# Two-layer transformer trunk with modulated norms, token mixing and routed experts

A Trainium2 kernel in raw Bass, and a series of changes to it. Each change is traced through the code, then its result is given.

The kernel runs 512 tokens of 1024 channels through two layers, each made of a modulated norm, a token mixer (attention with a gated convolution, then window pooling) and 16 routed experts. Every engine has its own instruction stream, and named semaphores with counted waits order them; Pool loads the modulation columns, gathers expert rows into `xg` and scatters results into `y_dram`. PE multiplies and transposes into PSUM, while Act and the DVE empty PSUM and do the norms, softmax and gating. When an expert has more than 128 tokens, an overflow branch makes 3 rounds over the 16 experts with one 128-slot buffer. In that branch `ov_idx`, `ov_xg`, `ov_y` and `ov_out` pass each trip from engine to engine, and `ov_link` orders the DVE's own dependent instructions.

## The inputs

The reference program's inputs, by name, type and shape:

~~~text
x: float32 [1, 512, 1024]
c: float32 [1, 1024]
w_ada: float32 [2, 1024, 6144]
b_ada: float32 [2, 6144]
norm_mix: float32 [2, 1024]
norm_ffn: float32 [2, 1024]
w_in: float32 [1, 1024, 2304]
w_out: float32 [1, 1024, 1024]
sinks: float32 [1, 8]
conv_w: float32 [1, 3, 512]
w_pool: float32 [1, 4, 256, 256]
pool_scale: float32 [1, 1024]
w_router: float32 [1024, 16]
b_router: float32 [16]
w_gate: float32 [2, 16, 1024, 256]
w_up: float32 [2, 16, 1024, 256]
w_down: float32 [2, 16, 256, 1024]
norm_final: float32 [1024]
~~~

## The kernel

This version passes the check below. Parts that the changes do not touch are left out, as marked.

~~~python
from contextlib import ExitStack
import concourse.bass as bass
from concourse import mybir
F32 = mybir.dt.float32
BF16 = mybir.dt.bfloat16
I32 = mybir.dt.int32
U32 = mybir.dt.uint32
ALU = mybir.AluOpType
ACT = mybir.ActivationFunctionType
AX = mybir.AxisListType
P = 128
SEQ, D = 512, 1024
T = SEQ // P
KD = D // P
LAYERS = 2
EPS = 1e-6
MODW = 6 * D
AC = 384
NCH = MODW // AC
N_FIRST = 6
IN_W = 2304
HD, HEADS, KVH = 64, 8, 2
GH = HEADS // KVH
AW = HEADS * HD
K0, V0, B0, C0, X0 = AW, AW + 128, AW + 256, AW + 256 + 512, AW + 256 + 1024
CC = 4
E, EG, EPG, FF = 16, 4, 4, 256
NSLOT = 4
FAR = 4096.0
HEAD_AT = [[kv * GH + 2 * (g % 2) + g // 2 for g in range(GH)] for kv in range(KVH)]
ATT_U = T * KVH
ROUNDS = SEQ // P - 1
C_ID, C_BEF, C_DIST, C_SLOT, C_ONE, C_INV, C_TOK, C_JLT, C_FST, C_END = (
    0, 128, 256, 512, 640, 768, 784, 792, 808, 812)
def trunk(nc, x, c, w_ada, b_ada, norm_mix, norm_ffn, w_in, w_out, sinks, conv_w, w_pool, pool_scale,
          w_router, b_router, w_gate, w_up, w_down, norm_final, consts, out, mod_dram, xhat_dram, y_dram):
    ctx = ExitStack()
    with ctx:
        ctx.enter_context(nc.allow_non_contiguous_dma(reason="vectors of 1024 channels, 128k + p at partition p"))
        def sb(name, shape, dt=F32):
            return ctx.enter_context(nc.sbuf_tensor(name, shape, dt))
        def sem(name):
            return ctx.enter_context(nc.semaphore(name))
# ... lines 44 to 50 left out
        SLOT = 3 * KD * FF
        ring = sb("ring", [P, 3 * SLOT])
        win = ring[:, 0:KD * IN_W].rearrange("p (k n) -> p k n", k=KD)
        def wslot(j):
            return ring[:, j * SLOT:(j + 1) * SLOT] if j < 3 else xu[:, 0:SLOT]
        def w_gu(j):
            return wslot(j)[:, 0:2 * KD * FF].rearrange("p (a k f) -> p a k f", a=2, k=KD)
        def w_dn(j):
            return wslot(j)[:, 2 * KD * FF:SLOT].rearrange("p (a d) -> p a d", a=2)
# ... lines 60 to 68 left out
        WORK = 42 * 256
        work = sb("work", [P, WORK])
        at = [0]
        def take(n):
            at[0] += n
            assert at[0] <= WORK, at[0]
            return work[:, at[0] - n:at[0]]
# ... lines 76 to 100 left out
        onehot_ov = yrow[:, 1, 0:T * P // 2].bitcast(BF16).rearrange("p (t s) -> p t s", t=T)
        onehot = yrow.rearrange("p b d -> p (b d)").bitcast(BF16).rearrange(
            "p (b t e s) -> p b t e s", b=2, t=T, e=EPG)
        small = xgT.rearrange("p b k s -> p (b k s)")
# ... lines 105 to 113 left out
        craw = sb("craw", [P, KD])
        modc = sb("modc", [P, 4, 2, KD])
        normc = sb("normc", [P, 4, KD])
        scl = sb("scl", [P, 4, KD])
        wr = sb("wr", [P, KD, E])
        brb = sb("brb", [P, E])
        snk = sb("snk", [P, 2, HEADS])
        cvw = sb("cvw", [P, 3, CC])
        eps = sb("eps", [P, 1])
        ss = sb("ss", [P, T])
        rstd = sb("rstd", [P, T])
        sm = sb("sm", [P, 2, 6, GH])
        flag = sb("flag", [P, LAYERS], I32)
        maxn = sb("maxn", [P, LAYERS])
        psA = ctx.enter_context(nc.psum_tensor("psA", [P, 1024], F32))
        ps2 = ctx.enter_context(nc.psum_tensor("ps2", [P, 512], F32))
        ps3 = ctx.enter_context(nc.psum_tensor("ps3", [P, 512], F32))
        ps4 = ctx.enter_context(nc.psum_tensor("ps4", [P, 512], F32))
        ps5 = ctx.enter_context(nc.psum_tensor("ps5", [P, 512], F32))
        psY = ctx.enter_context(nc.psum_tensor("psY", [P, 1024], F32))
# ... lines 134 to 136 left out
        x_in = sem("x_in")
        c_in, small_in, psc_in = sem("c_in"), sem("small_in"), sem("psc_in")
        eps_ready = sem("eps_ready")
        ada_in = [sem(f"ada_in{b}") for b in range(2)]
        win_in = [sem(f"win_in{b}") for b in range(2)]
        wout_in = sem("wout_in")
        wpool_in = sem("wpool_in")
        gu_in = [sem(f"gu_in{j}") for j in range(NSLOT)]
        dn_in = [sem(f"dn_in{j}") for j in range(NSLOT)]
        cond_ready = sem("cond_ready")
        mac_step = sem("mac_step")
        ada_mac = sem("ada_mac")
        ada_sum = sem("ada_sum")
        row_copied = sem("row_copied")
        mod_stored = [sem(f"mod_stored{b}") for b in range(2)]
        modc_in = [sem(f"modc_in{s}") for s in range(4)]
        gbc_in = sem("gbc_in")
        scl_ready = sem("scl_ready")
        sq_done = sem("sq_done")
        std_done = sem("std_done")
        xhat_ready = sem("xhat_ready")
        xhat_stored = sem("xhat_stored")
        uT_banked = sem("uT_banked")
        uT_act, uT_dve = sem("uT_act"), sem("uT_dve")
        h_ready = sem("h_ready")
        link_dve = sem("link_dve")
        link_act = sem("link_act")
        proj_ready = sem("proj_ready")
        kswap_in = sem("kswap_in")
        proj_act, proj_dve = sem("proj_act"), sem("proj_dve")
        scores_ready, scores_read = sem("scores_ready"), sem("scores_read")
        negmax_ready, exp_done = sem("negmax_ready"), sem("exp_done")
# ... lines 169 to 176 left out
        flag_ready = sem("flag_ready")
        xg_clear = sem("xg_clear")
        xg_in = [sem(f"xg_in{j}") for j in range(4)]
        xT_banked, xT_act, xT_dve = sem("xT_banked"), sem("xT_act"), sem("xT_dve")
# ... lines 181 to 188 left out
        ov_oh = [sem(f"ov_oh{l}") for l in range(LAYERS)]
        ov_link = [sem(f"ov_link{l}") for l in range(LAYERS)]
        ov_tab = [sem(f"ov_tab{l}") for l in range(LAYERS)]
        ov_idx = [sem(f"ov_idx{l}") for l in range(LAYERS)]
        ov_xg = [sem(f"ov_xg{l}") for l in range(LAYERS)]
        ov_xb = [sem(f"ov_xb{l}") for l in range(LAYERS)]
        ov_xT = [sem(f"ov_xT{l}") for l in range(LAYERS)]
# ... lines 196 to 203 left out
        N_SMALL = 11
        PROJ = [("q", i) for i in range(4)] + [("k", 0), ("v", 0)] + [(n, i) for i in range(CC) for n in "cxb"]
        ACT_SIDE = {"q", "k", "v", "c"}
        act_before = [sum(n in ACT_SIDE for n, _ in PROJ[:m]) for m in range(len(PROJ) + 1)]
        BESIDE = [([6], [7]), ([8], []), ([9], [10]), ([11], []), ([12], [13]), ([14], []), ([15], [16]), ([17], []),
                  ([], [])]
        def mod_waits(eng, n):
            for q in (n, n - 1):
                eng.wait_ge(mod_stored[q % 2], 16 * (q // 2 + 1))
        def loop_experts(eng, body, last=E):
            with eng.Fori(0, E // 4 - 1) as i:
                for j in range(4):
                    body(4 * i + j, j, i)
            for j in range(4):
                if E - 4 + j < last:
                    body(E - 4 + j, j, E // 4 - 1)
# ... lines 220 to 239 left out
        def _(sp):
            def load_ada(n):
                b = n % 2
                if isinstance(n, int):
                    if n >= 2:
                        sp.wait_ge(ada_mac, n - 1)
                        sp.wait_ge(ada_sum, n - 1)
                    l, q = n // NCH, n % NCH
                    src = w_ada[l, :, q * AC:(q + 1) * AC].rearrange("(p k) n -> p k n", k=KD)
                    row = b_ada[l:l + 1, q * AC:(q + 1) * AC]
                    sp.dma_start(adaw[:, b], src).then_inc(ada_in[b], 16)
                    sp.dma_start(brow[0:1, b, :], row).then_inc(ada_in[b], 16)
            def load_ada_1(q, b):
                src = w_ada[1, :, bass.ds(q * AC, AC)].rearrange("(p k) n -> p k n", k=KD)
                row = b_ada[1:2, bass.ds(q * AC, AC)]
                if not isinstance(q, int):
                    sp.lower_ap_dma(src)
                    sp.lower_ap_dma(row)
                sp.wait_ge(ada_sum, NCH + q - 1)
                sp.dma_start(adaw[:, b], src).then_inc(ada_in[b], 16)
                sp.dma_start(brow[0:1, b, :], row).then_inc(ada_in[b], 16)
            def load_expert(l, e, j):
# ... lines 262 to 279 left out
            sp.wait_ge(proj_ready, len(PROJ))
            sp.wait_ge(proj_dve, len(PROJ) - act_before[-1])
            sp.dma_start(wo_conv, w_out[0, AW:, :].rearrange("(c p) n -> p c n", p=P)).then_inc(wout_in, 16)
            sp.dma_start(wo_att, w_out[0, 0:AW, :].rearrange("(c p) n -> p c n", p=P)).then_inc(wout_in, 16)
            for e in range(3):
                load_expert(0, e, e)
            for l in range(LAYERS):
# ... lines 287 to 308 left out
                for t in range(T):
                    for a in range(2):
                        sp.dma_start(ycomb[:, t, a, :], y_dram[l][a * SEQ + t * P:a * SEQ + (t + 1) * P, :]
                                     ).then_inc(y_in[t], 16)
                if l == 0:
                    for e in range(3):
                        load_expert(1, e, e)
            for t in range(T):
                sp.wait_ge(out_ready, t + 1)
                sp.dma_start(out[0, t * P:(t + 1) * P, :], xhat[:, t, :]).then_inc(out_stored, 16)
            sp.wait_ge(out_stored, 16 * T)
        @block.gpsimd
        def _(pool):
            def load_cols(s, last_chunk):
                l, half = s // 2, s % 2
                mod_waits(pool, l * NCH + last_chunk)
                off = 3 * half * D
                for a in range(2):
                    src = mod_dram[l, off + a * D:off + (a + 1) * D]
                    src = src.rearrange("(k p) -> p k", p=P) if s == 2 else src.rearrange("(p k) -> p k", k=KD)
                    pool.dma_start(modc[:, s, a, :], src).then_inc(modc_in[s], 16)
            def load_gate(l, half):
                off = (3 * half + 2) * D
                mod_waits(pool, l * NCH + ((off + D - 1) // AC))
                pool.dma_start(gbc[:, :], mod_dram[l:l + 1, off:off + D].partition_broadcast(P)
                               .rearrange("p a d -> p (a d)")).then_inc(gbc_in, 16)
            load_cols(0, N_FIRST - 1)
            load_gate(0, 0)
            for u in range(ATT_U):
                b = u // KVH
                pool.wait_ge(rden_ready, u + 1)
                lo = 0 if b else P
                part = prob[:, u % 2, :, lo:]
                pool.tensor_tensor(part, part, sm[:, u % 2, 4, :].unsqueeze(2).broadcast_to([P, GH, 256 - lo]),
                                   ALU.mult).then_inc(prob_ready, 1)
            for l in range(LAYERS):
                load_cols(2 * l + 1, (5 * D - 1) // AC)
                pool.wait_ge(h_ready, (2 * l + 1) * T)
                load_gate(l, 1)
                pool.memset(xg[:, :, :], 0.0).then_inc(xg_clear, 1)
                pool.wait_ge(xg_clear, l + 1)
                pool.wait_ge(xhat_stored, 16 * T * (l + 1))
                def scatter(e):
                    pool.wait_ge(y_ready, l * E + e + 1)
                    pool.indirect_dma_start(
                        out=y_dram[l], out_offset=bass.IndirectOffsetOnAxis(dst_i[:, e:e + 1], 0),
                        in_=yrow[:, e % 2, :], in_offset=None, bounds_check=2 * SEQ - 1, oob_is_err=False
                    ).then_inc(y_out[e % 2], 16)
                for e in range(E):
                    if e % EPG == 0:
                        pool.wait_ge(table_ready, l * EG + e // EPG + 1)
                    if e >= 4:
                        pool.wait_ge(xT_banked, l * E + e - 3)
                    pool.indirect_dma_start(
                        out=xg[:, e % 4, :], out_offset=None, in_=xhat_dram[l],
                        in_offset=bass.IndirectOffsetOnAxis(tok_i[:, e:e + 1], 0),
                        bounds_check=SEQ - 1, oob_is_err=False).then_inc(xg_in[e % 4], 16)
                    if e >= 3:
                        scatter(e - 3)
                for e in range(E - 3, E):
                    scatter(e)
                for j in range(2):
                    pool.wait_ge(y_out[j], 16 * (E // 2) * (l + 1))
                pool.wait_ge(flag_ready, l + 1)
                most = pool.value_load(flag[0:1, l:l + 1], min_val=0, max_val=SEQ)
                bound, zero = pool.alloc_register(f"bound{l}"), pool.to_reg(0)
                with pool.If(most > P):
                    with pool.Fori(0, ROUNDS * E) as n:
                        pool.wait_ge(ov_idx[l], n + 1)
                        pool.reg_add(bound, zero, SEQ - 1)
                        pool.indirect_dma_start(
                            out=xg[:, 0, :], out_offset=None, in_=xhat_dram[l],
                            in_offset=bass.IndirectOffsetOnAxis(ovtok[:, 0:1], 0),
                            bounds_check=bound, oob_is_err=False).then_inc(ov_xg[l], 16)
                        pool.wait_ge(ov_y[l], n + 1)
                        pool.reg_add(bound, zero, 2 * SEQ - 1)
                        pool.indirect_dma_start(
                            out=y_dram[l], out_offset=bass.IndirectOffsetOnAxis(ovdst[:, 0:1], 0),
                            in_=yrow[:, 0, :], in_offset=None, bounds_check=bound, oob_is_err=False
                        ).then_inc(ov_out[l], 16)
                for t in range(T):
                    pool.wait_ge(y_in[t], 32 * (l + 1))
                    pool.tensor_tensor(ycomb[:, t, 0, :], ycomb[:, t, 0, :], ycomb[:, t, 1, :], ALU.add
                                       ).then_inc(y_summed, 1)
                if l == 0:
                    load_cols(2, N_FIRST - 1)
                    load_gate(1, 0)
                    pool.wait_ge(h_ready, 2 * T)
                    pool.dma_start(psc, pool_scale.partition_broadcast(P).rearrange("p a d -> p (a d)")
                                   ).then_inc(psc_in, 16)
            pool.dma_start(gbc[:, :], norm_final.rearrange("(a d) -> a d", a=1).partition_broadcast(P)
                           .rearrange("p a d -> p (a d)")).then_inc(gbc_in, 16)
        @block.scalar
        def _(act):
            alink = [0]
            def link(ins):
                alink[0] += 1
                ins.then_inc(link_act, 1)
                act.wait_ge(link_act, alink[0])
            act.dma_start(craw[:, :], c[0].rearrange("(p k) -> p k", k=KD)).then_inc(c_in, 16)
            act.dma_start(cst[:, :], consts).then_inc(const_in, 16)
            for t in range(T):
                act.dma_start(h[:, t, :], x[0, t * P:(t + 1) * P, :]).then_inc(x_in, 16)
            for s in range(4):
                src = (norm_ffn if s % 2 else norm_mix)[s // 2]
                src = src.rearrange("(k p) -> p k", p=P) if s == 2 else src.rearrange("(p k) -> p k", k=KD)
                act.dma_start(normc[:, s, :], src).then_inc(small_in, 16)
            act.dma_start(wr[:, :, :], w_router.rearrange("(p k) e -> p k e", k=KD)).then_inc(small_in, 16)
            act.dma_start(brb[:, :], b_router.rearrange("(a e) -> a e", a=1).partition_broadcast(P)
                          .rearrange("p a e -> p (a e)")).then_inc(small_in, 16)
            for kv in range(KVH):
                for odd in range(2):
                    src = sinks[:, kv * GH + odd:(kv + 1) * GH:2].partition_broadcast(P).rearrange("p a e -> p (a e)")
                    act.dma_start(snk[:, 0, kv * GH + 2 * odd:kv * GH + 2 * odd + 2], src).then_inc(small_in, 16)
            act.dma_start(cvw[:, :, :], conv_w[0].rearrange("j (c p) -> p j c", p=P)).then_inc(small_in, 16)
            wsrc = w_in[0].rearrange("(p k) n -> p k n", k=KD)
            act.dma_start(win[:, :, 0:B0], wsrc[:, :, 0:B0]).then_inc(win_in[0], 16)
            act.dma_start(win[:, :, B0:IN_W], wsrc[:, :, B0:IN_W]).then_inc(win_in[1], 16)
            act.wait_ge(c_in, 16)
            act.activation(cond[:, :], craw[:, :], ACT.Silu).then_inc(cond_ready, 1)
            def ada_row(n, b, sent):
                act.wait_ge(ada_sum, n + 1)
                act.wait_ge(mod_stored[b], 16 * sent)
                act.activation(mrow[0:1, b, :], ps5[0:1, 0:AC], ACT.Copy).then_inc(row_copied, 1)
            def ada_store(n, b, dst):
                act.wait_ge(row_copied, n + 1)
                act.dma_start(dst, mrow[0:1, b, :]).then_inc(mod_stored[b], 16)
            def ada_out(n):
                l, q = n // NCH, n % NCH
                ada_row(n, n % 2, n // 2)
                ada_store(n, n % 2, mod_dram[l:l + 1, q * AC:(q + 1) * AC])
            def norm(s):
                for t in range(T):
                    if s == 0:
                        act.wait_ge(x_in, 16 * T)
                    else:
                        act.wait_ge(h_ready, (s - 1) * T + t + 1)
                    link(act.activation(junk, h[:, t, :], ACT.Square, accum_out=ss[:, t:t + 1]))
                act.wait_ge(eps_ready, 1)
                act.activation(rstd[:, :], ss[:, :], ACT.Sqrt, bias=eps[:, 0:1], scale=1.0 / D).then_inc(std_done, 1)
            def spread(s):
                for k in range(0, KD, 2):
                    if k == 0:
                        act.wait_ge(scl_ready, s + 1)
                    act.wait_ge(uT_banked, KD * s + k + 1)
                    act.activation(uT[:, k, :], psA[:, 0:512], ACT.Identity, scale=scl[:, s, k:k + 1],
                                   bias=modc[:, s, 0, k:k + 1]).then_inc(uT_act, 1)
            for n in range(N_FIRST):
                ada_out(n)
            norm(0)
            spread(0)
            def empty(m):
                name, i = PROJ[m]
                if name not in ACT_SIDE:
                    return
                act.wait_ge(proj_ready, m + 1)
                bank = psY[:, (m % 2) * 512:(m % 2 + 1) * 512]
                if name == "q":
                    dst = qT[:, i, :]
                elif name == "k":
                    dst = kT
                elif name == "v":
                    dst = vtok.rearrange("p t n -> p (t n)")
                else:
                    dst = cuT[:, i, :]
                act.activation(dst, bank, ACT.Copy).then_inc(proj_act, 1)
                if name == "k":
                    act.wait_ge(proj_act, act_before[m + 1])
                    act.dma_start(kswap[HD:P], kT[0:HD]).then_inc(kswap_in, 16)
                    act.dma_start(kswap[0:HD], kT[HD:P]).then_inc(kswap_in, 16)
            def exps(u):
                b, pb = u // KVH, u % 2
                act.wait_ge(negmax_ready, u + 1)
                lo = 0 if b else P
                for g in range(GH):
                    act.activation(prob[:, pb, g, lo:], prob[:, pb, g, lo:], ACT.Exp, scale=HD ** -0.5,
                                   bias=sm[:, pb, 1, g:g + 1], accum_out=sm[:, pb, 2, g:g + 1])
                act.activation(sm[:, pb, 3, :], sm[:, pb, 5, :], ACT.Exp).then_inc(exp_done, 1)
            def empty_probT(u):
                b = u // KVH
                act.wait_ge(probT_banked, u + 1)
                if u:
                    act.wait_ge(att_banked, u)
                if b:
                    act.activation(probT[:, 0, :], ps2[:, :], ACT.Copy)
                act.activation(probT[:, 1, :], ps3[:, :], ACT.Copy).then_inc(probT_ready, 1)
            def empty_att(b):
                act.wait_ge(att_banked, KVH * (b + 1))
                act.activation(attnT[:, :, b * P:(b + 1) * P], ps4[:, :].rearrange("p (c s) -> p c s", c=4),
                               ACT.Copy).then_inc(att_ready, 1)
# ... lines 499 to 501 left out
            for u in range(ATT_U + 1):
# ... lines 503 to 508 left out
                for m in BESIDE[u][1]:
                    empty(m)
                if u and u % KVH == 0:
                    empty_att(u // KVH - 1)
                if u < 4:
                    ada_out(12 + u)
            def expert_loop(l):
                def xT_half(e, j, i):
                    act.wait_ge(xT_banked, l * E + e + 1)
                    for k in range(KD // 2):
                        ins = act.activation(xgT[:, j % 2, k, :], psA[:, k * P:(k + 1) * P], ACT.Identity,
                                             scale=scl[:, 2 * l + 1, k:k + 1], bias=modc[:, 2 * l + 1, 0, k:k + 1])
                    ins.then_inc(xT_act, 1)
                def silu(e, j, i):
                    act.wait_ge(gu_done, l * E + e + 1)
                    act.activation(sil[:, j % 2, :], gu_ps[j % 2][:, 0:FF], ACT.Silu).then_inc(sil_ready, 1)
# ... lines 525 to 545 left out
                with act.If(most > P):
                    with act.Fori(0, ROUNDS * E) as n:
                        act.wait_ge(ov_xb[l], n + 1)
                        for k in range(KD):
                            ins = act.activation(xgT[:, 0, k, :], psA[:, k * P:(k + 1) * P], ACT.Identity,
                                                 scale=scl[:, 2 * l + 1, k:k + 1],
                                                 bias=modc[:, 2 * l + 1, 0, k:k + 1])
                        ins.then_inc(ov_xT[l], 1)
                        act.wait_ge(ov_gu[l], n + 1)
# ... lines 555 to 569 left out
        def _(dve):
            dlink = [0]
            def link(ins):
                dlink[0] += 1
                ins.then_inc(link_dve, 1)
                dve.wait_ge(link_dve, dlink[0])
            def ada_mul(n, b, used):
# ... lines 577 to 579 left out
                for k in range(KD):
                    part = acc[:, b, k % 2, :]
                    if k < 2:
                        ins = dve.tensor_scalar(part, adaw[:, b, k, :], cond[:, k:k + 1], None, ALU.mult)
                    else:
                        dve.wait_ge(mac_step, n * (KD - 2) + k - 1)
                        ins = dve.scalar_tensor_tensor(part, adaw[:, b, k, :], cond[:, k:k + 1], part,
                                                       ALU.mult, ALU.add)
                    if k < KD - 2:
                        ins.then_inc(mac_step, 1)
                    elif k == KD - 1:
                        ins.then_inc(ada_mac, 1)
            def norm(s):
                dve.wait_ge(std_done, s + 1)
                link(dve.reciprocal(rstd[:, :], rstd[:, :]))
                for t in range(T):
                    dve.tensor_scalar(xhat[:, t, :], h[:, t, :], rstd[:, t:t + 1], None, ALU.mult
                                      ).then_inc(xhat_ready, 1)
            def spread(s):
                dve.wait_ge(modc_in[s], 32)
                dve.scalar_tensor_tensor(scl[:, s, :], modc[:, s, 1, :], 1.0, normc[:, s, :], ALU.add, ALU.mult
                                         ).then_inc(scl_ready, 1)
                dve.wait_ge(scl_ready, s + 1)
                for k in range(1, KD, 2):
                    dve.wait_ge(uT_banked, KD * s + k + 1)
                    dve.tensor_scalar(uT[:, k, :], psA[:, 512:1024], scl[:, s, k:k + 1], modc[:, s, 0, k:k + 1],
                                      ALU.mult, ALU.add).then_inc(uT_dve, 1)
            def mix_in(l, t):
                dve.wait_ge(mix_banked, l * T + t + 1)
                link(dve.tensor_tensor(mixt[:, t % 2, :], pair[t % 2][:, :], gbc[:, :], ALU.mult))
                dve.tensor_tensor(h[:, t, :], h[:, t, :], mixt[:, t % 2, :], ALU.add).then_inc(h_ready, 1)
            def ffn_in(l, t):
                dve.wait_ge(y_summed, l * T + t + 1)
                dve.tensor_tensor(h[:, t, :], h[:, t, :], ycomb[:, t, 0, :], ALU.add).then_inc(h_ready, 1)
            dve.memset(eps[:, :], EPS).then_inc(eps_ready, 1)
# ... lines 615 to 618 left out
            norm(0)
            dve.wait_ge(small_in, 16 * N_SMALL)
            spread(0)
            link(dve.tensor_scalar(snk[:, 1, :], snk[:, 0, :], HD ** 0.5, None, ALU.mult))
            def empty(m):
                name, i = PROJ[m]
# ... lines 625 to 628 left out
                if name == "x":
                    dve.wait_ge(proj_act, act_before[m])
                    ins = dve.tensor_tensor(cuT[:, i, :], cuT[:, i, :], bank, ALU.mult)
                    ins.then_inc(proj_dve, 1)
                    dve.wait_ge(proj_dve, m - act_before[m] + 1)
                    link(dve.tensor_scalar(convT[:, i, :], cuT[:, i, :], cvw[:, 2, i:i + 1], None, ALU.mult))
                    for back in (1, 2):
                        link(dve.scalar_tensor_tensor(convT[:, i, back:], cuT[:, i, 0:SEQ - back],
                                                      cvw[:, 2 - back, i:i + 1], convT[:, i, back:],
                                                      ALU.mult, ALU.add))
                else:
                    dve.tensor_tensor(convT[:, i, :], convT[:, i, :], bank, ALU.mult).then_inc(proj_dve, 1)
            def soften(u):
                b, kv, pb = u // KVH, u % KVH, u % 2
                lo = 0 if b else P
                dve.wait_ge(scores_ready, u + 1)
                if u >= 2:
                    dve.wait_ge(probT_banked, u - 1)
                for g in range(GH):
                    slope = 2.0 ** (-8.0 * (HEAD_AT[kv][g] + 1) / HEADS)
                    ins = dve.scalar_tensor_tensor(prob[:, pb, g, lo:], cst[:, C_DIST + lo:C_DIST + 256],
                                                   -slope * HD ** 0.5, psA[:, g * 256 + lo:(g + 1) * 256],
# ... lines 651 to 658 left out
            def divide(u):
                pb = u % 2
                dve.wait_ge(exp_done, u + 1)
                link(dve.tensor_tensor(sm[:, pb, 2, :], sm[:, pb, 2, :], sm[:, pb, 3, :], ALU.add))
                dve.reciprocal(sm[:, pb, 4, :], sm[:, pb, 2, :]).then_inc(rden_ready, 1)
# ... lines 664 to 677 left out
            def tiny(n, at0):
                return small[:, at0:at0 + n]
# ... lines 680 to 770 left out
            def expert_loop(l):
                def xT_half(e, j, i):
                    dve.wait_ge(xT_banked, l * E + e + 1)
                    for k in range(KD // 2, KD):
                        ins = dve.tensor_scalar(xgT[:, j % 2, k, :], psA[:, k * P:(k + 1) * P],
                                                scl[:, 2 * l + 1, k:k + 1], modc[:, 2 * l + 1, 0, k:k + 1],
                                                ALU.mult, ALU.add)
                    ins.then_inc(xT_dve, 1)
                def times_up(e, j, i):
                    dve.wait_ge(sil_ready, l * E + e + 1)
                    dve.tensor_tensor(hid[:, j % 2, :], sil[:, j % 2, :], gu_ps[j % 2][:, FF:2 * FF], ALU.mult
                                      ).then_inc(hid_ready, 1)
                def body(e, j, i):
# ... lines 784 to 792 left out
                    for a in range(2):
                        ins = dve.scalar_tensor_tensor(yrow[:, j % 2, a * 512:(a + 1) * 512],
                                                       psY[:, a * 512:(a + 1) * 512], gslot[:, bass.ds(e, 1)],
                                                       gbc[:, a * 512:(a + 1) * 512], ALU.mult, ALU.mult)
                    ins.then_inc(y_ready, 1)
                    if l == 0 and (not static or e + 1 < NCH):
                        ada_mul(NCH + e + 1, (j + 1) % 2, NCH // 2 + 2 * i + (j + 1) // 2)
                xT_half(0, 0, 0)
                xT_half(1, 1, 0)
                times_up(0, 0, 0)
                dve.wait_ge(gbc_in, 16 * (2 * l + 2))
                loop_experts(dve, body)
                dve.wait_ge(flag_ready, l + 1)
                most = dve.value_load(flag[0:1, l:l + 1], min_val=0, max_val=SEQ)
                with dve.If(most > P):
                    dve.wait_ge(y_out[1], 16 * (E // 2) * (l + 1))
                    with dve.Fori(0, ROUNDS) as r:
                        dve.wait_ge(ov_link[l], r * (1 + 2 * E))
                        dve.tensor_scalar(posm, posm, float(-P), None, ALU.add).then_inc(ov_link[l], 1)
                        with dve.Fori(0, E) as e:
                            n = r * E + e
                            dve.wait_ge(ov_link[l], r * (1 + 2 * E) + 1 + 2 * e)
                            dve.wait_ge(ov_out[l], 16 * n)
                            dve.tensor_copy(ovr, rtab[:, :, bass.ds(e, 1), :].rearrange("p t a c -> p t (a c)"))
                            dve.tensor_tensor(
                                onehot_ov, cst[:, C_SLOT:C_SLOT + P].unsqueeze(1).broadcast_to([P, T, P]),
                                posm[:, :, bass.ds(e, 1)].broadcast_to([P, T, P]),
                                ALU.is_equal).then_inc(ov_oh[l], 1)
                            dve.wait_ge(ov_tab[l], n + 1)
                            base = r * (1 + 2 * E) + 1 + 2 * e
                            dve.tensor_copy(ovtab[:, 0:6], ps4[:, 0:6]).then_inc(ov_link[l], 1)
                            dve.wait_ge(ov_link[l], base + 1)
                            dve.scalar_tensor_tensor(ovtok, ovtab[:, 0:1], FAR, ovtab[:, 1:2], ALU.add, ALU.add)
                            dve.scalar_tensor_tensor(ovdst, ovtab[:, 0:1], FAR, ovtab[:, 2:3], ALU.add, ALU.add)
                            dve.tensor_tensor(ovgate, ovtab[:, 3:4], ovtab[:, 4:5], ALU.add).then_inc(ov_link[l], 1)
                            dve.wait_ge(ov_link[l], base + 2)
                            dve.tensor_tensor(ovgate, ovgate, ovtab[:, 5:6], ALU.add).then_inc(ov_idx[l], 1)
                            dve.wait_ge(ov_sil[l], n + 1)
# ... lines 831 to 834 left out
                            for a in range(2):
                                ins = dve.scalar_tensor_tensor(yrow[:, 0, a * 512:(a + 1) * 512],
                                                               psY[:, a * 512:(a + 1) * 512], ovgate[:, 0:1],
                                                               gbc[:, a * 512:(a + 1) * 512], ALU.mult, ALU.mult)
                            ins.then_inc(ov_y[l], 1)
            def pool_means():
                for g in range(4):
                    w = 2 << g
                    src = uT[:, 2 * g:2 * g + 2, :]
                    cur, back = src, 1
                    step = 0
                    while back < w:
                        nxt = run[:, step % 2]
                        dve.tensor_copy(nxt[:, :, 0:back], cur[:, :, 0:back])
                        link(dve.tensor_tensor(nxt[:, :, back:], cur[:, :, back:], cur[:, :, 0:SEQ - back], ALU.add))
                        cur, back, step = nxt, 2 * back, step + 1
                    link(dve.tensor_tensor(cur[:, :, 0:w - 1], cur[:, :, 0:w - 1],
                                           cst[:, C_INV:C_INV + w - 1].unsqueeze(1).broadcast_to([P, 2, w - 1]),
                                           ALU.mult))
                    dve.tensor_tensor(pooled[:, 2 * g:2 * g + 2, 0:w - 1], cur[:, :, 0:w - 1], src[:, :, 0:w - 1],
                                      ALU.subtract)
                    link_next = dve.scalar_tensor_tensor(pooled[:, 2 * g:2 * g + 2, w - 1:], cur[:, :, w - 1:],
                                                         1.0 / w, src[:, :, w - 1:], ALU.mult, ALU.subtract)
                    link_next.then_inc(pooled_ready, 1)
                    dve.wait_ge(pooled_ready, g + 1)
# ... lines 860 to 884 left out
        def _(pe):
            def ada_total(n, b, used):
                pe.wait_ge(ada_mac, n + 1)
                pe.wait_ge(row_copied, n)
                pe.matmul(ps5[0:1, 0:AC], ones[:, 0:1], acc[:, b, 0, :], start=True, stop=False)
                pe.matmul(ps5[0:1, 0:AC], ones[:, 0:1], acc[:, b, 1, :], start=False, stop=False)
                pe.matmul(ps5[0:1, 0:AC], ones[0:1, 0:1], brow[0:1, b, :], start=False, stop=True
                          ).then_inc(ada_sum, 1)
# ... lines 893 to 909 left out
            def project(m):
# ... lines 911 to 918 left out
                if m >= 2:
                    if PROJ[m - 2][0] in ACT_SIDE:
                        pe.wait_ge(proj_act, act_before[m - 1])
                    else:
                        pe.wait_ge(proj_dve, m - 1 - act_before[m - 1])
                if name == "v":
                    for t in range(T):
# ... lines 926 to 934 left out
            def scores(u):
                b, kv = u // KVH, u % KVH
                if u == 0:
                    pe.wait_ge(proj_act, 6)
                    pe.wait_ge(kswap_in, 32)
                if u:
                    pe.wait_ge(scores_read, u)
# ... lines 942 to 949 left out
            def turn_prob(u):
                b = u // KVH
                pe.wait_ge(prob_ready, u + 1)
                if u:
                    pe.wait_ge(probT_ready, u)
                for kb in range(0 if b else 1, 2):
                    for g in range(GH):
                        ins = pe.transpose((ps3 if kb else ps2)[:, g * P:(g + 1) * P],
                                           prob[:, u % 2, g, kb * P:(kb + 1) * P], ident)
                ins.then_inc(probT_banked, 1)
            def attend(u):
                b, kv = u // KVH, u % KVH
                pe.wait_ge(probT_ready, u + 1)
                if kv == 0 and b:
                    pe.wait_ge(att_ready, b)
                for g in range(GH):
                    odd, i = g // 2, g % 2
                    dst = ps4[odd * HD:(odd + 1) * HD, (kv * 2 + i) * P:(kv * 2 + i + 1) * P]
                    for kb in range(0 if b else 1, 2):
                        ins = pe.matmul(dst, vtok[:, b - 1 + kb, kv * HD:(kv + 1) * HD],
                                        probT[:, kb, g * P:(g + 1) * P], start=(kb == 0 or b == 0), stop=(kb == 1))
                ins.then_inc(att_banked, 1)
# ... lines 972 to 987 left out
            def mix_out(t):
                ps = pair[t % 2]
                if t == 0:
                    pe.wait_ge(wout_in, 32)
                    pe.wait_ge(att_ready, T)
                    pe.wait_ge(proj_dve, len(PROJ) - act_before[-1])
                if t >= 2:
                    pe.wait_ge(h_ready, t - 1)
# ... lines 996 to 1002 left out
            def pool_out(t):
                ps = pair[t % 2]
                if t == 0:
                    pe.wait_ge(wpool_in, 16)
                    pe.wait_ge(pooled_ready, 4)
                if t >= 2:
                    pe.wait_ge(h_ready, 2 * T + t - 1)
                for g in range(4):
                    for q in range(2):
                        ins = pe.matmul(ps[:, g * 256:(g + 1) * 256], pooled[:, 2 * g + q, t * P:(t + 1) * P],
                                        wpool[:, 2 * g + q, :], start=(q == 0), stop=(q == 1))
                ins.then_inc(mix_banked, 1)
            def route(l):
                s = 2 * l + 1
                pe.wait_ge(uT_act, (s + 1) * KD // 2)
                pe.wait_ge(uT_dve, (s + 1) * KD // 2)
                pe.wait_ge(small_in, 16 * N_SMALL)
                for t in range(T):
                    for k in range(KD):
# ... lines 1022 to 1038 left out
            def expert_loop(l):
                def turn_in(e, j, i):
                    pe.wait_ge(xg_in[j % 4], 16 * (l * (E // 4) + i + 1))
                    pe.wait_ge(xT_act, l * E + e)
                    pe.wait_ge(xT_dve, l * E + e)
                    for k in range(KD):
                        ins = pe.transpose(psA[:, k * P:(k + 1) * P],
                                           xg[:, j % 4, :].rearrange("p (a k) -> p k a", k=KD)[:, k, :], ident)
                    ins.then_inc(xT_banked, 1)
                def first_product(e, j, i):
                    pe.wait_ge(xT_act, l * E + e + 1)
                    pe.wait_ge(xT_dve, l * E + e + 1)
                    pe.wait_ge(gu_in[j % 4], 32 * (l * (E // 4) + i + 1))
                    for k in range(KD):
                        ins = pe.matmul(gu_ps[j % 2][:, :].rearrange("p (a f) -> p a f", a=2), xgT[:, j % 2, k, :],
                                        w_gu(j % 4)[:, :, k, :], start=(k == 0), stop=(k == KD - 1))
                    ins.then_inc(gu_done, 1)
# ... lines 1056 to 1084 left out
                with pe.If(most > P):
                    with pe.Fori(0, ROUNDS * E) as n:
# ... lines 1087 to 1090 left out
                        ins.then_inc(ov_tab[l], 1)
                        pe.wait_ge(ov_xg[l], 16 * n + 16)
                        for k in range(KD):
                            ins = pe.transpose(psA[:, k * P:(k + 1) * P],
# ... lines 1095 to 1121 left out
_INS = ['x', 'c', 'w_ada', 'b_ada', 'norm_mix', 'norm_ffn', 'w_in', 'w_out', 'sinks', 'conv_w', 'w_pool', 'pool_scale',
# ... lines 1123 to 1142 left out
def kernel(**inputs):
# ... lines 1144 to 1148 left out
    for name in _INS:
        a = _np.ascontiguousarray(inputs[name])
        arrays[f"in_{name}_dram"] = a
        args.append(nc.dram_tensor(f"in_{name}_dram", a.shape, mybir.dt.from_np(a.dtype), kind="ExternalInput").ap())
    arrays["constants"] = _constants()
    args.append(nc.dram_tensor("constants", (P, C_END), F32, kind="ExternalInput").ap())
    args.append(nc.dram_tensor("out_dram", (1, SEQ, D), F32, kind="ExternalOutput").ap())
    args.append(nc.dram_tensor("mod_dram", (LAYERS, MODW), F32, kind="Internal").ap())
    args.append([nc.dram_tensor(f"xhat_dram{l}", (SEQ, D), F32, kind="Internal").ap() for l in range(LAYERS)])
    args.append([nc.dram_tensor(f"y_dram{l}", (2 * SEQ, D), F32, kind="Internal").ap() for l in range(LAYERS)])
# ... lines 1159 to 1161 left out
~~~

## The check

Each version is built for the chip and then run in the instruction-level simulator with its race detector on. The run must end, and the outputs must be finite and agree with the reference within bounds. A version can fail by a data race (a PSUM bank conflict among them), a semaphore race, a deadlock, NaN or inf, wrong values, a read of memory that it has not written, or a refusal by the build. The simulator fills memory that was never written with NaN and refuses most reads of bytes that still belong to an earlier tile.

## Change 1, to the kernel above

~~~diff
--- before.py
+++ after.py
@@ -371,20 +371,19 @@
                     pool.wait_ge(y_out[j], 16 * (E // 2) * (l + 1))
                 pool.wait_ge(flag_ready, l + 1)
                 most = pool.value_load(flag[0:1, l:l + 1], min_val=0, max_val=SEQ)
-                bound, zero = pool.alloc_register(f"bound{l}"), pool.to_reg(0)
                 with pool.If(most > P):
                     with pool.Fori(0, ROUNDS * E) as n:
                         pool.wait_ge(ov_idx[l], n + 1)
-                        pool.reg_add(bound, zero, SEQ - 1)
+                        pool.wait_ge(xg_clear, l + 1)
                         pool.indirect_dma_start(
                             out=xg[:, 0, :], out_offset=None, in_=xhat_dram[l],
                             in_offset=bass.IndirectOffsetOnAxis(ovtok[:, 0:1], 0),
-                            bounds_check=bound, oob_is_err=False).then_inc(ov_xg[l], 16)
+                            bounds_check=SEQ - 1, oob_is_err=False).then_inc(ov_xg[l], 16)
                         pool.wait_ge(ov_y[l], n + 1)
-                        pool.reg_add(bound, zero, 2 * SEQ - 1)
+                        pool.wait_ge(xg_clear, l + 1)
                         pool.indirect_dma_start(
                             out=y_dram[l], out_offset=bass.IndirectOffsetOnAxis(ovdst[:, 0:1], 0),
-                            in_=yrow[:, 0, :], in_offset=None, bounds_check=bound, oob_is_err=False
+                            in_=yrow[:, 0, :], in_offset=None, bounds_check=2 * SEQ - 1, oob_is_err=False
                         ).then_inc(ov_out[l], 16)
                 for t in range(T):
                     pool.wait_ge(y_in[t], 32 * (l + 1))
@@ -809,9 +808,9 @@
                     with dve.Fori(0, ROUNDS) as r:
                         dve.wait_ge(ov_link[l], r * (1 + 2 * E))
                         dve.tensor_scalar(posm, posm, float(-P), None, ALU.add).then_inc(ov_link[l], 1)
+                        dve.wait_ge(ov_link[l], r * (1 + 2 * E) + 1)
                         with dve.Fori(0, E) as e:
                             n = r * E + e
-                            dve.wait_ge(ov_link[l], r * (1 + 2 * E) + 1 + 2 * e)
                             dve.wait_ge(ov_out[l], 16 * n)
                             dve.tensor_copy(ovr, rtab[:, :, bass.ds(e, 1), :].rearrange("p t a c -> p t (a c)"))
                             dve.tensor_tensor(
~~~

The change gives the two overflow indirect DMAs constant bounds in place of register `bound`, puts `xg_clear` waits where the `reg_add`s stood, and moves the DVE's `ov_link[l]` wait in front of its inner loop. Two things are to be checked: whether each overflow DMA still uses its own bound and follows `ov_idx[l]` or `ov_y[l]`, and whether every inner pass still starts after the `ov_link[l]` increments it needs.

`bounds_check=SEQ - 1` is 511 and `bounds_check=2 * SEQ - 1` is 1023. `xhat_dram{l}` has 512 rows and `y_dram{l}` has 1024, so each constant names the last row of its own tensor, the values the two `reg_add`s put in `bound`. `pool.wait_ge(ov_idx[l], n + 1)` still stands before the gather and `pool.wait_ge(ov_y[l], n + 1)` before the scatter. `xg_clear` rises once per layer, and Pool already passed `pool.wait_ge(xg_clear, l + 1)` behind the memset, so the added waits are met on arrival and neither DMA loses its order.

`ov_link[l]` gains 1 from the `posm` subtraction and 2 in each pass, which makes 33 per round. The hoisted wait at 33r + 1 blocks the DVE until the subtraction completes, which covers pass 0. Pass `e` itself waits for `base + 2`, that is 33r + 3 + 2e, exactly the count that pass `e + 1` needs at its start. After `e` = 15 this is 33(r + 1), the next round's first wait. Every pass keeps its order.

Verdict: it passes the check.

Result: the version passed the check.

## Change 2, on top of change 1

~~~diff
--- before.py
+++ after.py
@@ -149,7 +149,7 @@
         ada_sum = sem("ada_sum")
         row_copied = sem("row_copied")
         mod_stored = [sem(f"mod_stored{b}") for b in range(2)]
-        modc_in = [sem(f"modc_in{s}") for s in range(4)]
+        modc_in = sem("modc_in")
         gbc_in = sem("gbc_in")
         scl_ready = sem("scl_ready")
         sq_done = sem("sq_done")
@@ -326,7 +326,7 @@
                 for a in range(2):
                     src = mod_dram[l, off + a * D:off + (a + 1) * D]
                     src = src.rearrange("(k p) -> p k", p=P) if s == 2 else src.rearrange("(p k) -> p k", k=KD)
-                    pool.dma_start(modc[:, s, a, :], src).then_inc(modc_in[s], 16)
+                    pool.dma_start(modc[:, s, a, :], src).then_inc(modc_in, 16)
             def load_gate(l, half):
                 off = (3 * half + 2) * D
                 mod_waits(pool, l * NCH + ((off + D - 1) // AC))
@@ -374,13 +374,11 @@
                 with pool.If(most > P):
                     with pool.Fori(0, ROUNDS * E) as n:
                         pool.wait_ge(ov_idx[l], n + 1)
-                        pool.wait_ge(xg_clear, l + 1)
                         pool.indirect_dma_start(
                             out=xg[:, 0, :], out_offset=None, in_=xhat_dram[l],
                             in_offset=bass.IndirectOffsetOnAxis(ovtok[:, 0:1], 0),
                             bounds_check=SEQ - 1, oob_is_err=False).then_inc(ov_xg[l], 16)
                         pool.wait_ge(ov_y[l], n + 1)
-                        pool.wait_ge(xg_clear, l + 1)
                         pool.indirect_dma_start(
                             out=y_dram[l], out_offset=bass.IndirectOffsetOnAxis(ovdst[:, 0:1], 0),
                             in_=yrow[:, 0, :], in_offset=None, bounds_check=2 * SEQ - 1, oob_is_err=False
@@ -595,7 +593,7 @@
                     dve.tensor_scalar(xhat[:, t, :], h[:, t, :], rstd[:, t:t + 1], None, ALU.mult
                                       ).then_inc(xhat_ready, 1)
             def spread(s):
-                dve.wait_ge(modc_in[s], 32)
+                dve.wait_ge(modc_in, 32 * (s + 1))
                 dve.scalar_tensor_tensor(scl[:, s, :], modc[:, s, 1, :], 1.0, normc[:, s, :], ALU.add, ALU.mult
                                          ).then_inc(scl_ready, 1)
                 dve.wait_ge(scl_ready, s + 1)
~~~

The change merges the four `modc_in` semaphores into one with cumulative waits and removes the two `xg_clear` waits from Pool's overflow loop. Two things are to be checked: whether `modc_in` can reach `32 * (s + 1)` only after both loads of `modc[:, s]` have landed, and whether each overflow indirect DMA builds and stays ordered with only the `ov_idx[l]` or `ov_y[l]` wait before it.

Each `load_cols(s, ...)` issues two Pool DMAs of 16 on the one `modc_in`: set 2 takes the count from 64 to 96, set 3 from 96 to 128. Between them Pool waits on `mod_stored` and on `pool.wait_ge(h_ready, 2 * T)`. That second count is met by layer 0's `ffn_in`, before the norm that feeds `spread(2)`. Nothing there waits for set 2 to land or for the DVE to pass `dve.wait_ge(modc_in, 32 * (s + 1))`. So all four DMAs can be in flight while the DVE waits for 96.

The Trainium skill's "DMA: Bandwidth & Descriptors" says each of 16 SDMA engines posts its own +1, and that a later DMA's completions can fill an earlier one's count. Increments from set 3 on engines that run ahead can complete the 96 while a slower engine's share of `modc[:, 2, 1]` is still landing, and `scl` is built from it. This wait can pass too early on the chip.

`xg_clear` was already awaited at `l + 1` behind the memset, and `ov_idx[l]` and `ov_y[l]` still precede their DMAs, so the overflow loop keeps its order.

Verdict: it fails with a semaphore race.

Result: the version failed with a semaphore race.

~~~text
SemaphoreRace: DVE (I-2639) waits for semaphore $127 modc_in >= 96, which can be met by Pool (I-679) (incremented it to 80), Pool (I-680) (incremented it to 96) and also by Pool (I-688) (incremented it to 112), Pool (I-689) (incremented it to 128): on hardware the wait may pass after either.
~~~

## Change 3, on top of change 1

~~~diff
--- before.py
+++ after.py
@@ -808,9 +808,9 @@
                     with dve.Fori(0, ROUNDS) as r:
                         dve.wait_ge(ov_link[l], r * (1 + 2 * E))
                         dve.tensor_scalar(posm, posm, float(-P), None, ALU.add).then_inc(ov_link[l], 1)
-                        dve.wait_ge(ov_link[l], r * (1 + 2 * E) + 1)
                         with dve.Fori(0, E) as e:
                             n = r * E + e
+                            dve.wait_ge(ov_link[l], r * (1 + 2 * E) + 1 + 2 * e)
                             dve.wait_ge(ov_out[l], 16 * n)
                             dve.tensor_copy(ovr, rtab[:, :, bass.ds(e, 1), :].rearrange("p t a c -> p t (a c)"))
                             dve.tensor_tensor(
~~~

The change moves the DVE's `ov_link[l]` wait from in front of the inner overflow loop to the head of each pass, with a threshold that grows with `e`. Two things are to be checked: whether earlier increments alone bring `ov_link[l]` to `r * (1 + 2 * E) + 1 + 2 * e` at each pass, and whether the `is_equal` into `onehot_ov` reads `posm` only after its subtraction completes.

Per round `ov_link[l]` is raised once by the `posm` subtraction, and per pass once by `dve.tensor_copy(ovtab[:, 0:6], ps4[:, 0:6])` and once by the first `ovgate` sum. With `E` = 16 that is 1 + 2 * 16 = 33 a round. When pass `e` of round `r` begins, r full rounds, one subtraction and `e` passes lie behind it, giving 33r + 1 + 2e. This is the new threshold to the unit, so the DVE waits for none of its own later increments. For `e` > 0 the preceding pass has already waited for `base + 2`, the same number, so the wait is met on arrival.

The subtraction is issued after `dve.wait_ge(ov_link[l], r * (1 + 2 * E))`, when exactly 33r increments have been made. Only its own completion supplies the next one. Pass 0 waits for 33r + 1, in front of the `tensor_copy` and of the `is_equal` that reads `posm`. No later pass writes `posm`, so all 16 comparisons of the round read the finished subtraction.

Verdict: it passes the check.

Result: the version passed the check.

## Change 4, to the kernel above

~~~diff
--- before.py
+++ after.py
@@ -809,9 +809,9 @@
                     with dve.Fori(0, ROUNDS) as r:
                         dve.wait_ge(ov_link[l], r * (1 + 2 * E))
                         dve.tensor_scalar(posm, posm, float(-P), None, ALU.add).then_inc(ov_link[l], 1)
+                        dve.wait_ge(ov_link[l], r * (1 + 2 * E) + 1)
                         with dve.Fori(0, E) as e:
                             n = r * E + e
-                            dve.wait_ge(ov_link[l], r * (1 + 2 * E) + 1 + 2 * e)
                             dve.wait_ge(ov_out[l], 16 * n)
                             dve.tensor_copy(ovr, rtab[:, :, bass.ds(e, 1), :].rearrange("p t a c -> p t (a c)"))
                             dve.tensor_tensor(
~~~

The change replaces the DVE's `ov_link[l]` wait at the head of every inner overflow pass with a single wait before that loop. Two things are to be checked: whether the `base + 2` wait inside one pass covers the `ov_link[l]` count the next pass needs, and whether every read of `posm` into `onehot_ov` follows the completed subtraction of its round.

Inside a pass `base` is `r * (1 + 2 * E) + 1 + 2 * e`, and with `E` = 16 that is 33r + 1 + 2e. The copy into `ovtab` and the first `ovgate` sum each add 1, and `dve.wait_ge(ov_link[l], base + 2)` stops the DVE until both have arrived. That count equals 33r + 1 + 2(e + 1), the number the removed wait would have asked for at the head of pass `e + 1`. After `e` = 15 it equals 33(r + 1), which is what the next round's first wait needs.

The subtraction on `posm` is issued once `ov_link[l]` stands at 33r, and its completion makes it 33r + 1. The new wait asks for that number and stands between the subtraction and `with dve.Fori(0, E) as e:`. No other instruction can supply the increment, because the passes that add more come after the wait. All 16 `is_equal` instructions of the round are therefore issued behind the completed write, and `posm` changes next only in the following round.

Verdict: it passes the check.

Result: the version passed the check.
